# A change to a kernel

A Trainium2 kernel in Tile. Each change is traced through the code before it is run; then its result is given, and at the end why.

## The inputs

From the reference program:

~~~python
D_MODEL = 2048
BATCH = 1
SEQ = 256
DEPTH = 1
HEAD_DIM = 128
ATTN_Q_HEADS = 16
ATTN_KV_HEADS = 4
ATTN_GROUP = ATTN_Q_HEADS // ATTN_KV_HEADS
IDX_HEADS = 16
IDX_DIM = 64
TOPK_MAX = 256
Q_BLOCK = 128
RET_HEADS = 8
RET_QK_DIM = 128
RET_V_DIM = 256
RET_CHUNK = 128
ROPE_BASE = 10000.0
D_FF = 4 * D_MODEL
EPS = 1e-6
ATTN_W = ATTN_Q_HEADS * HEAD_DIM
KV_W = ATTN_KV_HEADS * HEAD_DIM
IDX_Q_W = IDX_HEADS * IDX_DIM
RET_QK_W = RET_HEADS * RET_QK_DIM
RET_V_W = RET_HEADS * RET_V_DIM
IN_SPLITS = (ATTN_W, KV_W, KV_W, IDX_Q_W, IDX_DIM, IDX_HEADS,
             RET_QK_W, RET_QK_W, RET_V_W, RET_V_W, D_MODEL, D_MODEL)
D_IN = ATTN_W + 2 * KV_W + IDX_Q_W + IDX_DIM + IDX_HEADS + 2 * RET_QK_W + 2 * RET_V_W + 2 * D_MODEL
kernel_name = "hybrid_dsa_retention_gated_block"
_drawn_inputs = setup_inputs
def setup_inputs(seed: int = 0) -> dict:
    key = jax.random.key(seed)
    ks = jax.random.split(key, 14)
    def w(k, shape, fan_in):
        return jax.random.normal(k, shape, jnp.float32) * fan_in ** -0.5
    def gain(k, shape):
        return 1.0 + 0.02 * jax.random.normal(k, shape, jnp.float32)
    return {
        "x": jax.random.normal(ks[0], (BATCH, SEQ, D_MODEL), jnp.float32),
        "ln1_g": gain(ks[1], (DEPTH, D_MODEL)),
        "w_in": w(ks[2], (DEPTH, D_MODEL, D_IN), D_MODEL),
        "q_norm_g": gain(ks[3], (DEPTH, HEAD_DIM)),
        "k_norm_g": gain(ks[4], (DEPTH, HEAD_DIM)),
        "ret_gn_g": gain(ks[5], (DEPTH, RET_V_W)),
        "ret_gn_b": 0.02 * jax.random.normal(ks[6], (DEPTH, RET_V_W), jnp.float32),
        "w_up_attn": w(ks[7], (DEPTH, ATTN_W, D_MODEL), ATTN_W),
        "w_up_ret": w(ks[8], (DEPTH, RET_V_W, D_MODEL), RET_V_W),
        "w_out": w(ks[9], (DEPTH, D_MODEL, D_MODEL), D_MODEL),
        "ln2_g": gain(ks[10], (DEPTH, D_MODEL)),
        "w_ff1": w(ks[11], (DEPTH, D_MODEL, D_FF), D_MODEL),
        "w_ff2": w(ks[12], (DEPTH, D_FF, D_MODEL), D_FF),
    }
def setup_inputs(seed=0):
    import zlib
    import numpy as np
    out = dict(_drawn_inputs(seed))
    spreads = {}
    factors = {'ln1_g': 2.672,
     'q_norm_g': 8.0,
     'k_norm_g': 8.0,
     'ret_gn_g': 8.0,
     'ret_gn_b': 8.0,
     'ln2_g': 9.87}
    for name, (base, spread) in spreads.items():
        noise = np.random.default_rng([zlib.crc32(name.encode()), seed]).standard_normal(out[name].shape)
        drawn = base * np.exp(spread * noise) if base else spread * noise
        out[name] = __import__('jax').numpy.asarray(drawn.astype(out[name].dtype))
    for name, factor in factors.items():
        out[name] = (out[name] * factor).astype(out[name].dtype)
    return out
~~~

## The kernel

This version passes the check below. Parts that the changes do not touch are left out, as marked.

~~~python
import math
from contextlib import ExitStack
import numpy as np
import concourse.bass as bass
import concourse.tile as tile
from concourse import mybir
from concourse._compat import with_exitstack
F32 = mybir.dt.float32
F32R = mybir.dt.float32r
I32 = mybir.dt.int32
AF = mybir.ActivationFunctionType
ALU = mybir.AluOpType
AX = mybir.AxisListType
P = 128
D = 2048
S = 256
T = S // P
DK = D // P
BN = 512
HD = 128
NKV = 4
GRP = 4
IH = 16
ID = 64
RH = 8
RD = 128
RV = 256
DFF = 4 * D
KC, HC = 4, 2
FG = 8
NG = DFF // (FG * P)
TOPK = min(256, S // 4)
EPS = 1e-6
BIG = 1e30
GONE = -3e38
OFF_AQ, OFF_AK, OFF_AV, OFF_IQ = 0, 2048, 2560, 3072
OFF_RQ, OFF_RK, OFF_RV, OFF_RG, OFF_GA, OFF_GB = 4176, 5200, 6224, 8272, 10320, 12368
IN = 368
IW = 3 * IN
C_ID = 0
C_CM = 128
C_DEC = 256
C_END = 2304
def constants():
    f = np.float32
    c = np.zeros((P, C_END), f)
    c[:, C_ID:C_ID + P] = np.eye(P, dtype=f)
    i = np.arange(P)
    c[:, C_CM:C_CM + P] = np.where(i[None, :] <= i[:, None], f(-BIG), f(-2 * BIG))
    lg = np.log(1.0 - np.exp2(-5.0 - np.arange(RH))).astype(f)
    diff = (i[None, :] - i[:, None]).astype(f)
    for h in range(RH):
        own, far = (np.exp((lg[h] * d).astype(np.float64)).astype(f) for d in (np.maximum(diff, 0), diff + f(P)))
        d = C_DEC + 2 * h * P
        c[:, d:d + P], c[:, d + P:d + 2 * P] = np.where(diff >= 0, own, f(0)), far
    inv = (10000.0 ** (-np.arange(0, RD, 2, dtype=np.float64) / RD)).astype(f)
    ang = (np.arange(S, dtype=f)[:, None] * inv[None, :]).astype(f).astype(np.float64)
    cos, sin = np.cos(ang).astype(f), np.sin(ang).astype(f)
    tab = np.zeros((P, 2, T, 2, RD), f)
    for k, sc in enumerate((f(1), f(RD ** -0.5))):
        for t in range(T):
            cs, sn = cos[t * P:(t + 1) * P] * sc, sin[t * P:(t + 1) * P] * sc
            tab[:, k, t, 0] = np.concatenate([cs, cs], 1)
            tab[:, k, t, 1] = np.concatenate([-sn, sn], 1)
    return c, tab.reshape(P, -1)
def stream():
    b = []
    def cols(key, off, n):
        b.extend(((key, i), "w_in", 0, DK, off + i * BN, BN) for i in range(n))
# ... lines 70 to 92 left out
HK = DK // 2
QUARTERS = {"A": (0, 0), "B": (0, 1), "C": (HK, 1), "D": (HK, 0)}
X11, X12, X22, G5, G6, G3, G7, X21 = 0, 1, 2, 3, 4, 5, 6, 6
PRODUCTS = ((X11, "A"), (G5, "A"), (G7, "B"), (G3, "C"), (G6, "C"), (X12, "D"), (X22, "D"))
ORDER = (0, 1, 3, 2, 4, 5, 6)
SUMS = {3: ("A", "B", 0), 6: ("A", "B", 1), 9: ("B", "C", 0), 12: ("B", "C", 1),
        15: ("C", "A", 0), 18: ("C", "A", 1), 22: ("D", "C", 0), 25: ("D", "C", 1)}
F2_HALVES = (1, 0)
def merged(g):
    f = iter([("F2", g - 1, i, h, s) for i in range(D // BN) for h in F2_HALVES for s in range(KC // HC)])
    out = []
    for n, p in enumerate(ORDER):
        for h in range(HK // KC):
            out += [("Q", g, n, h, s) for s in range(KC // HC)]
            if g > 1 or (n, h) > (0, 0):
                out.append(next(f))
        if p == 4:
            out.append(next(f))
    return out + list(f)
PAIR = (("UR", 0), ("UR", 1))
PARTS = ((0, 1, 2), (3,))
BESIDE = {"GA": "UA", "GB": "RG"}
def beside(key, u):
    f = iter([((BESIDE[key], 2 * u + i), h, s) for i in (1, 0) for h in range(DK // KC) for s in range(KC // HC)])
    begin = (key, u) == ("GA", 0)
    out = [next(f) for _ in range(4 if begin else 0)]
    for n, p in enumerate(ORDER):
        for h in range(HK // KC):
            out += [("Q", (key, u), n, h, s) for s in range(KC // HC)]
            if not begin or 2 * n + h not in (0, 10, 13):
                out.append(next(f))
        if p == 4:
            out.append(next(f))
    return out + list(f)
@with_exitstack
def block_kernel(ctx, tc, cst, rot, xt, gains, w, x, ret_gn_g, ret_gn_b, out):
    nc = tc.nc
    x, out = x[0], out[0]
    cp = ctx.enter_context(tc.tile_pool(name="cp", bufs=1))
    wp = ctx.enter_context(tc.tile_pool(name="wp", bufs=1))
    rp = ctx.enter_context(tc.tile_pool(name="rp", bufs=1, side="right"))
    sp = ctx.enter_context(tc.tile_pool(name="sp", bufs=1, side="right"))
    px = ctx.enter_context(tc.tile_pool(name="px", bufs=1, side="right"))
    ap = [ctx.enter_context(tc.tile_pool(name="a0", bufs=1)), tc.alloc_tile_pool(name="a1", bufs=1, reuse_waits="tile")]
    ep = tc.alloc_tile_pool(name="ep", bufs=1, side="right", reuse_waits="tile")
    dp = ctx.enter_context(tc.tile_pool(name="dp", bufs=1, space=bass.MemoryType.DRAM))
    PS = {}
    def banks(**n):
        for pool in reversed(list(PS.values())):
            pool.release()
        PS.clear()
        for name, bufs in n.items():
            PS[name] = tc.alloc_tile_pool(name=name + str(len(uid)), bufs=bufs, space=bass.MemoryType.PSUM, reuse_waits="tile")
        uid.append(0)
    uid = [0]
    ONE = dict(pm=4, pt=2, pa=2)
    TWO = dict(pf=4, pq=3, pt=1)
    THREE = dict(pt=1, pq=3, pf=4)
    banks(**ONE)
    W_NORM, W_SOFT, W_GN = 3, 5, 7
    n_stg, n_mid, n_sm = 8, {"ep": 12, "e4": 20}, 24
    late = {"ep": ep, "stg": ep}
    n_stage = [0]
    def nm(s):
        uid[0] += 1
        return f"{s}_{uid[0]}"
    def stage(shape=(P, BN)):
        n_stage[0] += 1
        pool, bufs = (late["stg"], 2) if n_stage[0] % 4 == 0 and "stg" in late else (sp, n_stg - 2)
        return pool.tile(list(shape), F32, tag="stg", name=nm("stg"), bufs=bufs)
    def mid(shape, dtype=F32):
        return late["ep"].tile(list(shape), dtype, tag="mid", name=nm("mid"), bufs=n_mid[late["ep"].name])
    def small(w):
        return sp.tile([P, w], F32, tag="small", name=nm("small"), bufs=n_sm)
    def psum_t():
        return PS["pt"].tile([P, BN], F32, tag="pt", name=nm("pt"))
    def psum_a():
        return PS["pa"].tile([P, BN], F32, tag="pa", name=nm("pa"))
    def act_pair(slot):
        a = ap[slot].tile([P, DK, 2, S], F32R, tag="act", name=nm("act"))
        return a[:, :, 0, :], a[:, :, 1, :], a
    work = []
    def step():
        for g in list(work):
            if next(g, work) is work:
                work.remove(g)
    def drain():
        while work:
            step()
    gT = cp.tile([P, 2 * DK + 2], F32, name="gT")
    nc.scalar.dma_start(gT, gains)
    g1, g2 = gT[:, 0:DK], gT[:, DK:2 * DK]
    gq, gk = gT[:, 2 * DK:2 * DK + 1], gT[:, 2 * DK + 1:2 * DK + 2]
    xts = px.tile([P, DK, S], F32, tag="big2", name="xts")
    nc.scalar.dma_start(xts[:, :1, :], xt[:, :1, :])
    xsb = [stage() for _ in range(T * 4)]
    csb = cp.tile([P, C_DEC], F32, name="csb")
    ident = csb[:, C_ID:C_ID + P]
    cmk = csb[:, C_CM:C_CM + P]
    warm = cp.tile([P, P], F32, name="warm")
    nc.vector.memset(warm, 0.0)
    wps = psum_a()
    for _ in range(11):
        nc.tensor.matmul(wps[:, :P], warm, warm, start=True, stop=True)
    wout = small(8)
    nc.scalar.activation(wout, warm[:, :8], AF.Copy)
    nc.vector.memset(warm, 1.0)
    at, B, use, off = {}, {}, [], 0
    for key, name, _, nk, _, n in stream():
        B[key] = (nk, n)
        for h in range(nk // KC):
            at[key, h] = (w[off:off + KC * P * n].rearrange("(p c n) -> p c n", p=P, c=KC), n)
            if name != "w_ff2" and key[0] not in QUARTERS and key[0] not in BESIDE.values() and key not in PAIR:
                use += [(z, h, s) for s in range(KC // HC) for z in {("AK", 0): (), ("I", 0): (("AK", 0), key)}.get(key, (key,))]
            off += KC * P * n
        if key == ("RG", 3):
            use += [z for gate in BESIDE for u in range(2) for z in beside(gate, u)]
# ... lines 210 to 214 left out
    def tile_of(item):
        if item[0] == "Q":
            return (PRODUCTS[ORDER[item[2]]][1], item[1], item[3]), 0
        if item[0] == "F2":
            return item[:4], 0
        return item[0], item[1]
    def sum_of(item):
        if item[0] == "Q":
            one = SUMS.get(4 * item[2] + 2 * item[3] + item[4])
            if one:
                return [((x, item[1], one[2]), 0) for x in one[:2]]
        return []
# ... lines 227 to 239 left out
    def ring(key):
        return key[0][0] in BESIDE.values() or (key[0][0] == "F2" and key[0][1] < NG - 1)
    LOAD_AHEAD, SPLIT_AHEAD = 8, 2
    HT = KC // HC
    XROWS = (3, 5, 6, 7)
    def load(i):
# ... lines 246 to 250 left out
        else:
            pool, tag, bufs = rp, "raw", 4
            if key[0][0] in QUARTERS:
                phase = type(key[0][1])
                quarter[phase] = quarter.get(phase, 0) + 1
                if (quarter[phase] - 1) % 6 >= 4:
                    pool, tag, bufs = late["f2"], "rawb", 2
            r = raws[key] = pool.tile([P, KC, BN], F32, tag=tag, name=nm("raw"), bufs=bufs)
        if i >= 2 * DK // KC:
            nc.sync.dma_start(r[:, :, :n], src)
        elif i % 2:
            (one, n0), k = at[loads[i - 1]], i // 2 * KC
            pieces = ((0, 1), (1, 1), (2, 2)) if i == 1 else ((0, 2), (2, 2))
            for c0, c in pieces:
                if k + c0:
# ... lines 266 to 273 left out
    def split(i):
        item = use[i]
        key, h = tile_of(item), item[-1]
        raw, n = raws[key], at[key][1]
        if sum_of(item):
            one, two = (raws[z] for z in sum_of(item))
            nc.vector.tensor_tensor(one, one, two, op=ALU.add)
        pool, bufs = wp, 3
        if i % 4 == 3 and "f1" in late and (late["f1_to"] is None or i < late["f1_to"]):
            pool, bufs = late["f1"], 1
            fourth.add(i)
        hi = pool.tile([P, HC, BN], F32R, tag="whi", name=nm("whi"), bufs=bufs)
        lo = pool.tile([P, HC, BN], F32R, tag="wlo", name=nm("wlo"), bufs=bufs)
        for c0, nk in ((0, 1), (1, 1)) if i < 4 else ((0, HC),):
            src = raw[:, h * HC + c0:h * HC + c0 + nk, :n]
            a, b = hi[:, c0:c0 + nk, :n], lo[:, c0:c0 + nk, :n]
            nc.scalar.activation(a, src, AF.Copy)
            nc.vector.tensor_tensor(b, src, a.bitcast(F32), op=ALU.subtract)
        parts[i] = (hi, lo)
    def room(i):
        return not ring(loads[i]) or second_w[0] - n_second[0] // HT < 2
    def depth(i):
        j = i + (3 - i) % 4
        return SPLIT_AHEAD + (j in fourth or (j == i + 3 and "f1" in late and (late["f1_to"] is None or j < late["f1_to"])))
    def ahead(i):
        for _ in range(2):
            while next_load[0] < len(loads) and first_use[next_load[0]] <= i + LOAD_AHEAD and room(next_load[0]):
                load(next_load[0])
                next_load[0] += 1
            while next_split[0] < min(len(use), i + depth(i) + 1):
                n_second[0] += ring(tile_of(use[next_split[0]]))
                split(next_split[0])
                next_split[0] += 1
    def weights(what):
        i = now[0]
        assert use[i] == what, (use[i], what)
        now[0] += 1
        ahead(i)
        return parts.pop(i)
    def run_block(key, act, before=None, ps=None, k0=0, k1=None):
        nk, n = B[key]
        ps = ps or [PS["pm"].tile([P, BN], F32, tag="pm", name=nm("pm")) for _ in range(T)]
        for k in range(k0, k1 or nk):
            if k % HC == 0:
                ws = weights((key, k // KC, k % KC // HC))
            if before:
                before(k)
            step()
            products(ps, [p[:, :n] for p in (ws[0][:, k % HC], ws[1][:, k % HC])], [act(k, t) for t in range(T)], k == 0, k == nk - 1)
        return [p[:, :n] for p in ps]
    def products(ps, ws, xs, first, last, skip=False):
        hi, lo = ws
        for p, (h, l) in zip(ps, xs):
            d = p[:, :hi.shape[-1]]
            nc.tensor.matmul(d, h, hi, start=first, stop=False, skip_group_check=skip)
            nc.tensor.matmul(d, h, lo, start=False, stop=False, skip_group_check=skip)
            nc.tensor.matmul(d, l, hi, start=False, stop=last, skip_group_check=skip)
    def of(a):
        return lambda k, t: tuple(z[:, k, t * P:(t + 1) * P] for z in a[:2])
    def rsqrt(v, n, mul):
        a, y, u = small(n), small(n), small(n)
        nc.vector.tensor_scalar(a, v, mul, EPS, op0=ALU.mult, op1=ALU.add)
        nc.vector.tensor_scalar(y.bitcast(I32), a.bitcast(I32), -0.5, float(0x5F3759DF), op0=ALU.mult, op1=ALU.add)
        for _ in range(3):
            nc.vector.tensor_tensor(u, y, y, op=ALU.mult)
            nc.vector.scalar_tensor_tensor(u, u, -0.5, a, op0=ALU.mult, op1=ALU.mult)
            nc.vector.scalar_tensor_tensor(y, u, 1.5, y, op0=ALU.add, op1=ALU.mult)
        return y
    def split_into(act, k0, nk, t, ps):
        src = ps.rearrange("p (c i) -> p c i", c=nk)
        hi = act[0][:, k0:k0 + nk, t * P:(t + 1) * P]
        lo = act[1][:, k0:k0 + nk, t * P:(t + 1) * P]
        nc.scalar.activation(hi, src, AF.Copy)
        nc.vector.tensor_tensor(lo, src, hi.bitcast(F32), op=ALU.subtract)
    def transpose_in(act, k0, t, src, wait=2):
        for _ in range(wait):
            yield
        ps = psum_t()
        for c in range(4):
            nc.tensor.transpose(ps[:, c * P:(c + 1) * P], src[:, c * P:(c + 1) * P], ident)
        split_into(act, k0, 4, t, ps)
    hT = act_pair(0)
    ss1 = small(T * 4)
    def prepare(k):
        for c in range(k + 2 if k else 0, min(k + 3, DK)):
            g, src = g1[:, c:c + 1], xts[:, c, :]
            nc.scalar.activation(hT[0][:, c, :], src, AF.Copy, scale=g)
            nc.vector.scalar_tensor_tensor(hT[1][:, c, :], src, g, hT[0][:, c, :].bitcast(F32),
                                           op0=ALU.mult, op1=ALU.subtract)
    def squares(k):
        if k == 6:
            nc.sync.dma_start(csb, cst[:, :C_DEC])
        for i in {8: (0, 1), 10: (2, 3), 11: (4, 5), 13: (6, 7)}.get(k, ()):
            nc.scalar.activation(xsb[i], xsb[i], AF.Square, accum_out=ss1[:, i:i + 1])
    psK, psI = ([PS["pm"].tile([P, BN], F32, tag="pm", name=nm("pm")) for _ in range(T)] for _ in range(2))
    for k in range(0, DK, HC):
        run_block(("AK", 0), of(hT), before=lambda c: (prepare(c), squares(c)), ps=psK, k0=k, k1=k + HC)
        psI = run_block(("I", 0), of(hT), ps=psI, k0=k, k1=k + HC)
    ss = small(T)
    nc.vector.tensor_reduce(ss, ss1.rearrange("p (t i) -> p t i", t=T), axis=AX.X, op=ALU.add)
    r1 = cp.tile([P, T], F32, name="r1")
    nc.vector.tensor_copy(r1, rsqrt(ss, T, 1.0 / D))
    rows = [r1[:, t:t + 1] for t in range(T)]
    rho = cp.tile([P, 1], F32, name="rho")
    nc.vector.reciprocal(rho, rows[0])
    nc.vector.tensor_tensor(rho, rho, rows[1], op=ALU.mult)
    def evict(dst, ps, t, func=AF.Copy):
        nc.scalar.activation(dst, ps, func, scale=rows[t])
    def evicted(ps, t):
        a = stage()
        evict(a, ps, t)
        return a
    def head_squares(ps):
        hs = small(4 * T)
        for t in range(T):
            sq = stage()
            for h in range(4):
                c = slice(h * HD, (h + 1) * HD)
                nc.scalar.activation(sq[:, c], ps[t][:, c], AF.Square, scale=rows[t], accum_out=hs[:, 4 * t + h:4 * t + h + 1])
        return hs
    def scaled_heads(ps, hs):
        r = rsqrt(hs, 4 * T, 1.0 / HD)
        for t in range(T):
            z = r[:, 4 * t:4 * t + 4]
            late["scaled_r"] = nc.vector.tensor_scalar(z, z, rows[t], None, op0=ALU.mult).ins
        yield
        normed = []
        for t in range(T):
            a = stage()
            for h in range(4):
                c = slice(h * HD, (h + 1) * HD)
                nc.scalar.activation(a[:, c], ps[t][:, c], AF.Copy, scale=r[:, 4 * t + h:4 * t + h + 1])
            normed.append(a)
        return normed
    def row_heads(tiles):
        hs = small(4 * T)
        for t, a in enumerate(tiles):
            sq = stage()
            nc.scalar.activation(sq, a, AF.Square)
            nc.vector.tensor_reduce(hs[:, 4 * t:4 * t + 4], sq.rearrange("p (h d) -> p h d", h=4), axis=AX.X, op=ALU.add)
# ... lines 414 to 420 left out
    def heads_T(norm, dsts, g, wait):
        tiles = yield from norm
        for _ in range(wait):
            yield
        for t, a in enumerate(tiles):
            pst = psum_t()
            for h in range(4):
                nc.tensor.transpose(pst[:, h * P:(h + 1) * P], a[:, h * P:(h + 1) * P], ident)
            pst, dst = pst.rearrange("p (h i) -> p h i", h=4), dsts[t]
            if isinstance(dst, list):
                nc.scalar.activation(dst[0], pst, AF.Copy, scale=g)
                nc.vector.scalar_tensor_tensor(dst[1], pst, g, dst[0].bitcast(F32), op0=ALU.mult, op1=ALU.subtract)
            else:
                nc.scalar.activation(dst, pst, AF.Copy, scale=g)
            yield
    kT = ep.tile([P, NKV, S], F32, tag="kT", name="kT")
    vv = px.tile([P, 2, T, NKV * HD], F32R, tag="big2", name="vv")
    work.append(heads_T(row_heads([evicted(psK[t], t) for t in range(T)]), [kT[:, :, t * P:(t + 1) * P] for t in range(T)], gk, 2 * W_NORM))
    iqs = ep.tile([P, T, IW], F32, tag="big", name="iqs")
    for i in range(3):
        ps = run_block(("I", i), of(hT)) if i else psI
        for t in range(T):
            evict(iqs[:, t, i * IN:(i + 1) * IN], ps[t], t)
    mb = []
    def indexer():
        ik2 = mid([P, T, 2, ID])
        iw = cp.tile([P, T, IH], F32, name="iw")
        nc.vector.tensor_copy(ik2, iqs[:, :, IH * ID:IH * ID + ID].unsqueeze(2).to_broadcast([P, T, 2, ID]))
        nc.vector.tensor_scalar(iw, iqs[:, :, IH * ID + ID:IW], IH ** -0.5, None, op0=ALU.mult)
        iqT = ep.tile([P, IH // 2, S], F32, tag="a1", name="iqT")
        ikT = mid([P, S])
        yield
        for c in range(0, IH // 2, 2):
            ps = psum_t()
            for a in range(2):
                for t in range(T):
                    nc.tensor.transpose(ps[:, (2 * a + t) * P:(2 * a + t + 1) * P], iqs[:, t, (c + a) * P:(c + a + 1) * P], ident)
            nc.scalar.activation(iqT[:, c:c + 2, :], ps.rearrange("p (a s) -> p a s", a=2), AF.Copy)
            yield
        ps = psum_t()
        for t in range(T):
            nc.tensor.transpose(ps[:, t * P:(t + 1) * P], ik2[:, t].rearrange("p a b -> p (a b)"), ident)
        nc.vector.tensor_copy(ikT, ps[:, :S])
        yield
        yield
        def logits(t, h0):
            n = (t + 1) * P
            per = BN // n
            banks = [z() for z in (psum_a, psum_t) for _ in range(2)]
            for a in range(2 * per):
                for e in range(2):
                    c = a % per * n
                    nc.tensor.matmul(banks[a // per * 2 + e][:, c:c + n],
                                     iqT[e * ID:(e + 1) * ID, h0 // 2 + a, t * P:(t + 1) * P],
                                     ikT[e * ID:(e + 1) * ID, :n], start=True, stop=True)
            rl = [stage() for _ in banks]
            for r, b in zip(rl, banks):
                nc.scalar.activation(r, b, AF.Relu)
            return [rl[a // per * 2 + e][:, a % per * n:(a % per + 1) * n] for a in range(2 * per) for e in range(2)]
        sc = [mid([P, (t + 1) * P]) for t in range(T)]
        for t, h0 in ((0, 0), (1, 0), (1, IH // 2)):
            heads = logits(t, h0)
            yield
            for h, src in enumerate(heads, h0):
                if h == 0:
                    nc.vector.tensor_scalar(sc[t], src, iw[:, t, h:h + 1], None, op0=ALU.mult)
                else:
                    nc.vector.scalar_tensor_tensor(sc[t], src, iw[:, t, h:h + 1], sc[t], op0=ALU.mult, op1=ALU.add)
                if h % 4 == 3:
# ... lines 490 to 502 left out
        for t in range(T):
            n = (t + 1) * P
            m = ep.tile([P, n], F32, tag=f"mb{t}", name=f"mb{t}")
# ... lines 506 to 518 left out
    def attend(j, ps, hs):
        qT = [mid([P, GRP, P]), [mid([P, GRP, P], F32R) for _ in range(2)]]
        yield
        yield from heads_T(scaled_heads(ps, hs), qT, gq, W_NORM + (j == 0))
        for t in range(T):
            work.append(attend_tile(j, t, qT[t]))
    def attend_tile(j, t, qT):
        while len(mb) < T:
            yield
        if "keys" not in late:
            keys = late["keys"] = ep.tile([P, 2, NKV, S], F32R, tag="a1", name="keys")
            nc.scalar.activation(keys[:, 0], kT, AF.Copy)
            with tc.issue_after(late["scaled_r"]):
                nc.vector.tensor_tensor(keys[:, 1], kT, keys[:, 0].bitcast(F32), op=ALU.subtract)
            yield
        keys = late["keys"]
        n = (t + 1) * P
        per = BN // n
        mx, sm = small(GRP), small(GRP)
        scs = []
        for h0 in range(0, GRP, per):
            s = mid([P, per, n])
            ps = psum_a()
            for a in range(per):
                d = ps[:, a * n:(a + 1) * n]
                if t:
                    products([d], [keys[:, z, j, :] for z in range(2)], [[z[:, h0 + a, :] for z in qT]], True, True)
                else:
                    nc.tensor.matmul(d, qT[:, h0 + a, :], kT[:, j, :n], start=True, stop=True)
            nc.vector.tensor_tensor(s, ps.rearrange("p (a s) -> p a s", a=per),
                                    mb[t].unsqueeze(1).to_broadcast([P, per, n]), op=ALU.add)
            m, z = mx[:, h0:h0 + per], sm[:, h0:h0 + per]
            nc.vector.tensor_reduce(m, s, axis=AX.X, op=ALU.max)
            nc.vector.tensor_scalar(m, m, -scale, None, op0=ALU.mult)
            for a in range(per):
                nc.scalar.activation(s[:, a, :], s[:, a, :], AF.Exp, bias=m[:, a:a + 1], scale=scale,
                                     accum_out=z[:, a:a + 1])
            nc.vector.reciprocal(z, z)
            nc.vector.tensor_tensor(s, s, z.unsqueeze(2).to_broadcast([P, per, n]), op=ALU.mult)
            scs.append(s)
            yield
        for _ in range(W_SOFT):
            yield
        pTs = []
        for c in range(t + 1):
            ps = psum_t()
            for h in range(GRP):
                nc.tensor.transpose(ps[:, h * P:(h + 1) * P], scs[h // per][:, h % per, c * P:(c + 1) * P], ident)
            pT = [mid([P, BN], F32R) for _ in range(2)]
            nc.scalar.activation(pT[0], ps, AF.Copy)
            nc.vector.tensor_tensor(pT[1], ps, pT[0].bitcast(F32), op=ALU.subtract)
            pTs.append(pT)
            yield
        yield
        po = psum_a()
        for c, pT in enumerate(pTs):
            products([po], pT, [tuple(vv[:, a, c, j * HD:(j + 1) * HD] for a in range(2))], c == 0, c == t)
        split_into(oT, GRP * j, GRP, t, po)
    for j in range(NKV):
        ps = run_block(("AQ", j), of(hT))
        hs = head_squares(ps)
        if j:
            drain()
        work.append(attend(j, ps, hs))
    rqkd = dp.tile([P, 2, 2, T, BN], F32, name="rqkd")
    mgd, sgbd, sgd = (dp.tile([P, T, D], F32, name=z) for z in ("mgd", "sgbd", "sgd"))
    late["n_rot"] = late["scaled"] = 0
    def rotated(a, t, which, i):
        last = (which, i) == (1, 1)
        for _ in range(6 if which == i == 0 else 2 * t if last else 0):
            yield
        b, c = stage(), stage()
        av, cv = (z.rearrange("p (h s d) -> p h s d", h=4, s=2) for z in (a, c))
        tb = late["rtab"][:, which, t]
        nc.vector.tensor_tensor(b.rearrange("p (h d) -> p h d", h=4), a.rearrange("p (h d) -> p h d", h=4),
                                tb[:, 0].unsqueeze(1).to_broadcast([P, 4, RD]), op=ALU.mult)
        yield
        for s in range(2):
            nc.vector.tensor_tensor(cv[:, :, s, :], av[:, :, 1 - s, :],
                                    tb[:, 1, s * 64:(s + 1) * 64].unsqueeze(1).to_broadcast([P, 4, 64]), op=ALU.mult)
        late["n_rot"] += last
        yield
        nc.vector.tensor_tensor(b, b, c, op=ALU.add)
        yield
        for _ in range(3):
            yield
        pst = psum_t()
        for h in range(4):
            nc.tensor.transpose(pst[:, h * P:(h + 1) * P], b[:, h * P:(h + 1) * P], ident)
        nc.scalar.activation(c, pst, AF.Copy)
        nc.gpsimd.dma_start(rqkd[:, which, i, t], c)
    def forms_h():
        diag, ps = stage((P, P)), psum_t()
        nc.vector.tensor_scalar(diag, ident, rho, None, op0=ALU.mult)
        nc.tensor.matmul(ps[:, :P], warm, diag, start=True, stop=True)
        ratio = e2.tile([P, P], F32, name="ratio")
        nc.scalar.activation(ratio, ps[:, :P], AF.Copy)
        yield
        X2 = late["X2"] = gp.tile([P, 2, HK, P], F32, tag="g3", name="X2")
        X1, tmp = (e2.tile([P, HK, P], F32, name=nm("X1")) for _ in range(2))
        def whole(d, t, half):
            hi, lo = (hT[a][:, half * HK:half * HK + HK, t * P:(t + 1) * P].bitcast(F32) for a in range(2))
            nc.vector.tensor_tensor(d, hi, lo, op=ALU.add)
        def put(g, d, a, b):
            nc.vector.tensor_tensor(d, a, b, op=ALU.subtract)
            nc.scalar.activation(g[0], d, AF.Copy)
            yield
            nc.vector.tensor_tensor(g[1], d, g[0].bitcast(F32), op=ALU.subtract)
            for _ in range(5):
                yield
        for half in range(2):
            whole(X2[:, half], 1, half)
            yield
            for q in range(0, HK, 4):
                z = X2[:, half, q:q + 4]
                nc.vector.tensor_tensor(z, z, ratio.unsqueeze(1).to_broadcast([P, 4, P]), op=ALU.mult)
                yield
        late["X2 made"] = True
        whole(X1, 0, 0)
        for _ in range(2):
            yield
        yield from put([G[:, 2, a] for a in range(2)], tmp, X2[:, 0], X1)
        yield from put([G[:, 0, a] for a in range(2)], tmp, X2[:, 0], X2[:, 1])
        yield from put([G[:, 1, a] for a in range(2)], X1, X1, tmp)
        whole(tmp, 0, 1)
        for _ in range(2):
            yield
        while late["scaled"] < 4:
            yield
        late["G3"] = gp.tile([P, 2, HK, P], F32R, tag="g3", name="G3")
        yield from put([late["G3"][:, a] for a in range(2)], tmp, tmp, X1)
        late["forms"] = True
    def scaled(b):
        assert late["X2 made"]
        late["scaled"] = b + 1
        z = late["X2"][:, b // 2, b % 2 * 4:b % 2 * 4 + 4]
        hi, lo = (hT[a][:, 4 * b:4 * b + 4, P:] for a in range(2))
        nc.scalar.activation(hi, z, AF.Copy)
        nc.vector.tensor_tensor(lo, z, hi.bitcast(F32), op=ALU.subtract)
    for which, key in ((0, "RQ"), (1, "RK")):
        for i in range(2):
            last = (which, i) == (1, 0)
            ps = run_block((key, i), of(hT), before=(lambda k: scaled(k // 4 - 1) if k in (4, 8, 12) else None) if last else None)
            if which == i == 0:
                drain()
                ep.release()
                gp = tc.alloc_tile_pool(name="gp", bufs=1, reuse_waits="tile")
                spare = [gp.tile([P, HC, BN], F32R, tag=z, name="spare_" + z) for z in ("whi", "wlo")]
                G = gp.tile([P, 3, 2, HK, P], F32R, name="G")
                late["stg"] = e2 = tc.alloc_tile_pool(name="e2", bufs=1, side="right", reuse_waits="tile")
                del late["stg"]
                late["rtab"] = e2.tile([P, 2, T, 2, RD], F32, name="rtab")
                late["rawc"] = px.tile([P, 2, KC, BN], F32, tag="big2", name="rawc")
                nc.gpsimd.dma_start(late["rtab"].rearrange("p a b c d -> p (a b c d)"), rot)
            for t in range(T):
                work.append(rotated(evicted(ps[t], t), t, which, i))
            if which == i == 0:
                work.append(forms_h())
            if last:
                scaled(3)
                rows[1] = rows[0]
# ... lines 680 to 683 left out
    def form_h(f, k):
        if f == G3:
            return tuple(late["G3"][:, a, k, :] for a in range(2))
        if f >= G5:
            f -= f > G3
            return tuple(G[:, f - G5, a, k, :] for a in range(2))
        t, k0 = {X11: (0, 0), X12: (0, HK), X22: (1, HK)}[f]
        return tuple(hT[a][:, k0 + k, t * P:(t + 1) * P] for a in range(2))
    def first(item, b, e, form, put):
        _, g, n, h, s = item
# ... lines 694 to 698 left out
        if own:
            b[p] = PS["pq"].tile([P, BN], F32, tag="pq", name=nm("pq"))
# ... lines 701 to 706 left out
        if p in (0, 1, 2):
            e[p] = stage()
            nc.scalar.activation(e[p], b[p], AF.Copy)
        elif p == 4:
            e["u"] = stage()
            add(e["u"], b[2], e[0], ALU.subtract)
            add(e[2], e["u"], e[2], ALU.subtract)
# ... lines 714 to 721 left out
    def branch(item, act):
        (_, i), h, s = item
        ws = weights(item)
        step()
        if (h, s) == (0, 0):
            acc[i] = [PS["pf"].tile([P, BN], F32, tag="pf", name=nm("pf")) for _ in range(T)]
        for c in range(HC):
            k = h * KC + s * HC + c
            products(acc[i], (ws[0][:, c], ws[1][:, c]), [act(k, t) for t in range(T)], k == 0, k == DK - 1)
    def gated(u, done, ready):
        for t, i in list(ready):
            if done[i] == DK // HC:
                z = ready.pop((t, i))
                nc.vector.tensor_tensor(z, acc[2 * u + i][t], z, op=ALU.mult)
                nc.gpsimd.dma_start(mgd[:, t, (2 * u + i) * BN:(2 * u + i + 1) * BN], z)
    def silu(i):
        for t in range(T):
            z = stage()
            evict(z, acc[i][t], t, AF.Sigmoid)
            nc.vector.scalar_tensor_tensor(z, acc[i][t], rows[t], z, op0=ALU.mult, op1=ALU.mult)
            nc.gpsimd.dma_start(sgd[:, t, i * BN:(i + 1) * BN], z)
    for gate, u in ((z, u) for z in BESIDE for u in range(2)):
        b, e, ready, done = {}, {}, {}, [0, 0]
        def put(*ys):
            for (t, i), z, src in ys:
                evict(z, src, t, AF.Sigmoid)
                if gate == "GA":
                    ready[t, i] = z
                else:
                    nc.gpsimd.dma_start(sgbd[:, t, (2 * u + i) * BN:(2 * u + i + 1) * BN], z)
        for item in beside(gate, u):
            if item[0] == "Q":
                if "f2" not in late:
                    while late["n_rot"] < T or "forms" not in late:
                        step()
                    e2.release()
                    late["f2"] = e3 = tc.alloc_tile_pool(name="e3", bufs=1, side="right", reuse_waits="tile")
                first(item, b, e, form_h, put)
            else:
                branch(item, of(oT if gate == "GA" else hT))
                i = item[0][1] - 2 * u
                done[i] += 1
# ... lines 764 to 774 left out
    late["ep"] = late["stg"] = e4 = tc.alloc_tile_pool(name="e4", bufs=1, side="right", reuse_waits="tile")
    rqT = e4.tile([P, RH, S], F32, tag="rqT", name="rqT")
    rk = px.tile([P, RH * (S + 2 * P)], F32, tag="big2", name="rk")
    rkT = rk[:, :RH * S].rearrange("p (h s) -> p h s", h=RH)
    dec = rk[:, RH * S:].rearrange("p (h z i) -> p h z i", h=RH, z=2)
    def split_pair(dst, src):
        nc.scalar.activation(dst[0], src, AF.Copy)
        nc.vector.tensor_tensor(dst[1], src, dst[0].bitcast(F32), op=ALU.subtract)
    def decayed(j, am):
        h0 = 2 * j
        for _ in range(16 if j == 0 else 1):
            yield
        psA = [psum_a() for _ in range(T)]
        for t, ps in enumerate(psA):
            n = S - t * P
            for a in range(2):
                nc.tensor.matmul(ps[:, a * n:(a + 1) * n], rkT[:, h0 + a, t * P:(t + 1) * P], rqT[:, h0 + a, t * P:], start=True, stop=True)
        for t, ps in enumerate(psA):
            w = T - t
            z = stage()[:, :2 * w * P]
            four = lambda y: y.rearrange("p (a z i) -> p a z i", a=2, z=w)
            nc.vector.tensor_tensor(four(z), four(ps[:, :2 * w * P]), dec[:, h0:h0 + 2, :w], op=ALU.mult)
            split_pair(am[t], z)
    def retain(j, gb, rv, sg, am):
        for _ in range(2):
            yield
        ys = []
        for t in range(T):
            psy = psum_a()
            for a in range(2):
                c = slice(a * RV, (a + 1) * RV)
                for u in range(t + 1):
                    m = slice((a * (T - u) + t - u) * P, (a * (T - u) + t - u + 1) * P)
                    products([psy[:, c]], [v[:, c] for v in rv[u]], [[z[:, m] for z in am[u]]], u == 0, u == t)
            y = stage()
            nc.scalar.activation(y, psy, AF.Copy)
            ys.append(y)
            yield
        yield from normed(j, ys, gb, sg)
    def normed(j, ys, gb, sg):
# ... lines 815 to 826 left out
        for t in range(T):
# ... lines 828 to 835 left out
            nc.vector.tensor_tensor(y, y, sg[t], op=ALU.mult)
            work.append(transpose_in(rT, 4 * j, t, y, W_GN))
    for j in range(4):
        if j < 2:
            i = j
            for t in range(T):
                for which, dst in enumerate((rqT, rkT)):
                    nc.gpsimd.dma_start(dst[:, 4 * i:4 * i + 4, t * P:(t + 1) * P], rqkd[:, which, i, t].rearrange("p (h s) -> p h s", h=4))
            nc.gpsimd.dma_start(dec[:, 4 * i:4 * i + 4], cst[:, C_DEC + 8 * i * P:C_DEC + 8 * (i + 1) * P].rearrange("p (h z d) -> p h z d", h=4, z=2))
        gb, sg = [], []
        for src in (ret_gn_g, ret_gn_b):
            g = mid([P, BN])
            nc.gpsimd.dma_start(g, src[:, j * BN:(j + 1) * BN].to_broadcast([P, BN]))
            gb.append(g)
        for t in range(T):
            z = mid([P, BN])
            nc.gpsimd.dma_start(z, sgd[:, t, j * BN:(j + 1) * BN])
            sg.append(z)
        am = [[mid([P, BN], F32R) for _ in range(2)]]
# ... lines 855 to 867 left out
    def gates(i):
        ms = [mid([P, BN]) for _ in range(T)]
        for t, m in enumerate(ms):
            nc.gpsimd.dma_start(m, mgd[:, t, i * BN:(i + 1) * BN])
            nc.gpsimd.dma_start(sgb[:, t, i * BN:(i + 1) * BN], sgbd[:, t, i * BN:(i + 1) * BN])
        return ms
    for _, i in PAIR:
        if pair:
            sgb = px.tile([P, T, D], F32, tag="big2", name="sgb")
# ... lines 877 to 879 left out
    for i in range(4):
        ms = mss[i] if i in pair else gates(i)
        ps = run_block(("UR", i), of(rT), ps=pair.get(i), k0=len(PARTS[0]) * KC if i in pair else 0)
        for t, m in enumerate(ms):
            g = sgb[:, t, i * BN:(i + 1) * BN]
# ... lines 885 to 887 left out
    x2 = px.tile([P, T, D], F32, tag="big2", name="x2")
# ... lines 889 to 894 left out
    late["f1"] = ctx.enter_context(tc.tile_pool(name="f1", bufs=1, reuse_waits="tile"))
    late["f2"] = ctx.enter_context(tc.tile_pool(name="f2", bufs=1, side="right", reuse_waits="tile"))
    late["stg"] = late["f2"]
    sums = dp.tile([P, T, D], F32, name="sums")
    ss2 = cp.tile([P, T * 4], F32, name="ss2")
    xf = late["f1"].tile([P, 2, len(PRODUCTS), HK, P], F32R, tag="xf", name="xf")
    xr = [late["f2"].tile([P, T, HK, P], F32, tag="rawb", name=nm("xr"), bufs=2) for _ in range(2)]
    def both(i, src, n=1, cols=slice(None)):
        hi, lo = (xf[:, a, i:i + n, cols, :] for a in range(2))
        nc.scalar.activation(hi, src, AF.Copy)
        nc.vector.tensor_tensor(lo, src, hi.bitcast(F32), op=ALU.subtract)
    def next_norm(i):
        xs = []
        for t in range(T):
            a = stage()
            nc.scalar.activation(a, x2[:, t, i * BN:(i + 1) * BN], AF.Copy, scale=rs[:, t:t + 1])
            xs.append(a)
        yield
        half, c0 = divmod(4 * i, HK)
        for k in range(0, 4, 2):
            ps = psum_t()
            for c in range(2):
                for t in range(T):
                    nc.tensor.transpose(ps[:, (2 * c + t) * P:(2 * c + t + 1) * P], xs[t][:, (k + c) * P:(k + c + 1) * P], ident)
            for c in range(2):
                nc.scalar.activation(xr[half][:, :, c0 + k + c, :], ps[:, c * S:(c + 1) * S].rearrange("p (t s) -> p t s", t=T),
                                     AF.Copy, scale=g2[:, 4 * i + k + c:4 * i + k + c + 1])
            yield
        for t in range(T):
            both(((X11, X21), (X12, X22))[half][t], xr[half][:, t:t + 1, c0:c0 + 4, :], 1, slice(c0, c0 + 4))
    def forms():
        late["rawc"] = px.tile([P, 2, KC, BN], F32, tag="big2", name="rawc")
# ... lines 927 to 930 left out
        for _ in range(5):
# ... lines 932 to 934 left out
        for _ in range(5):
# ... lines 936 to 938 left out
        for _ in range(5):
# ... lines 940 to 942 left out
    for i in range(4):
        ps = run_block(("O", i), of(mT))
        for t in range(T):
            z = x2[:, t, i * BN:(i + 1) * BN]
            nc.vector.tensor_tensor(z, ps[t], z, op=ALU.add)
            junk = stage()
            nc.scalar.activation(junk, z, AF.Square, accum_out=ss2[:, 4 * t + i:4 * t + i + 1])
            nc.scalar.dma_start(sums[:, t, i * BN:(i + 1) * BN], z)
        if i == 2:
            ss = small(T)
            nc.vector.tensor_reduce(ss, ss2.rearrange("p (t i) -> p t i", t=T)[:, :, :3], axis=AX.X, op=ALU.add)
            rs = cp.tile([P, T], F32, name="rs")
# ... lines 955 to 959 left out
    q2 = cp.tile([P, T], F32, name="q2")
    def norm_end():
        yield from next_norm(3)
        yield from forms()
        ss = small(T)
        nc.vector.tensor_reduce(ss, ss2.rearrange("p (t i) -> p t i", t=T), axis=AX.X, op=ALU.add)
        rec = small(T)
        nc.vector.reciprocal(rec, rs)
        nc.vector.tensor_tensor(rec, rec, rsqrt(ss, T, 1.0 / D), op=ALU.mult)
        nc.vector.tensor_tensor(q2, rec, rec, op=ALU.mult)
    work.append(norm_end())
    def squared(y, src):
        nc.scalar.activation(y, src, AF.Relu)
        nc.scalar.activation(y, y, AF.Square)
        return y
    def put(*new):
        for (t, i), z, src in new:
            ys[t, i] = squared(z, src)
        for (t, i), _, _ in new:
            hidden(g, t, i)
    def form(f, k):
        return tuple(xf[:, a, f, k, :] for a in range(2))
    def hidden(g, t, i):
        work.append(transpose_in([z[:, g % 2 * FG:] for z in hid[:2]], 4 * i, t, ys.pop((t, i))))
    blocks = ((X11, X21), (X12, X22))
    ys = {}
    for i in (1, 0):
        ps = run_block(("F1", i), lambda k, t: form(blocks[k // HK][t], k % HK))
        for t in range(T):
            ys[t, i] = squared(stage(), ps[t])
            if i:
                hidden(0, t, i)
# ... lines 992 to 996 left out
    def last_block(ws, h, s):
# ... lines 998 to 1002 left out
        for t, cols, items in ends:
            ps, z = (z[t][:, cols] for z in (acc[i], acc["x", i]))
            if cols.start:
                ps = PS["pq"].tile([P, BN], F32, tag="pq", name=nm("pq"))[:, cols]
# ... lines 1007 to 1013 left out
    def second(item):
        _, g, i, h, s = item
        ws = weights(item)
        step()
        if (h, s) == (F2_HALVES[0], 0):
            acc[i] = [PS["pf"].tile([P, BN], F32, tag="pf", name=nm("pf")) for _ in range(T)]
            if g == NG - 1:
                acc["x", i] = [stage() for _ in range(T)]
                for t in range(T):
                    nc.sync.dma_start(acc["x", i][t], sums[:, t, i * BN:(i + 1) * BN])
# ... lines 1024 to 1031 left out
        if (h, s) == (F2_HALVES[-1], HT - 1):
            for t in range(T):
                if g < NG - 1:
                    z = late["f2"].tile([P, BN], F32, tag="ev", name=nm("ev"), bufs=2)
                    nc.scalar.activation(z, ps[t], AF.Copy, scale=q2[:, t:t + 1])
                    nc.gpsimd.dma_start(sums[:, t, i * BN:(i + 1) * BN], z, accum_op=ALU.add)
                else:
                    z = acc["x", i][t]
                    nc.vector.scalar_tensor_tensor(z, ps[t], q2[:, t:t + 1], z, op0=ALU.mult, op1=ALU.add)
# ... lines 1041 to 1043 left out
    for g in range(1, NG):
        b, e = {}, {}
        for item in merged(g):
            if item[0] == "F2":
                second(item)
            else:
                first(item, b, e, form, put)
    while now[0] < len(use):
        second(use[now[0]])
    banks()
_INS = ["x", "ret_gn_g", "ret_gn_b"]
_OUTS = [((1, S, D), "float32")]
def kernel(**inputs):
# ... lines 1057 to 1062 left out
    tiles = []
    for _, name, k0, nk, c0, n in stream():
# ... lines 1065 to 1069 left out
    for name, a in named:
        a = np.ascontiguousarray(a)
        arrays[f"in_{name}_dram"] = a
        args.append(nc.dram_tensor(f"in_{name}_dram", a.shape, mybir.dt.from_np(a.dtype), kind="ExternalInput").ap())
    for i, (shape, dtype) in enumerate(_OUTS):
        dt = mybir.dt.from_np(np.dtype(dtype))
        args.append(nc.dram_tensor(f"out_{i}_dram", shape, dt, kind="ExternalOutput").ap())
    with tile.TileContext(nc) as tc:
# ... lines 1078 to 1082 left out
~~~

## The check

Each version is built for the chip and then run in the instruction-level simulator with its race detector on. The run must end, and the outputs must be finite and agree with the reference within bounds. A version can fail by a data race, a semaphore race, a deadlock, NaN or inf, wrong values, a read of memory that it has not written, or a refusal by the build. The simulator fills memory that was never written with NaN and refuses most reads of bytes that still belong to an earlier tile. Tile gives a tile its slot at its first write; tiles of one tag take their slots in the order in which the code first writes them, while other ready work may be reordered; a deadlock over slots is found when the kernel is built. The race detector takes semaphore waits and drains, with what follows from them, as order. Queue order serves between TensorE's matmuls and transposes, except in the row-tile case below; on another engine it does not order a compute instruction's write after an earlier compute instruction's read, whatever the distance. It also counts as data races, when nothing orders them, two engines on one PSUM bank and 32-partition quadrant, reads included; two matmuls from different row tiles of one tiling mode into one bank and quadrant; and two Pool instructions in which different Q7 cores both read or both write the same 16 partitions, the cores being counted from each operand's start partition. A wait on an engine's compute instruction covers its earlier compute instructions. Most reads of SBUF or PSUM bytes last written under another tensor's name are refused, padding included.

## Change 1, to the kernel above

~~~diff
--- before.py
+++ after.py
@@ -8,6 +8,7 @@
 F32 = mybir.dt.float32
 F32R = mybir.dt.float32r
 I32 = mybir.dt.int32
+U16 = mybir.dt.uint16
 AF = mybir.ActivationFunctionType
 ALU = mybir.AluOpType
 AX = mybir.AxisListType
@@ -149,7 +150,7 @@
     TWO = dict(pf=4, pq=3, pt=1)
     THREE = dict(pt=1, pq=3, pf=4)
     banks(**ONE)
-    W_NORM, W_SOFT, W_GN = 3, 5, 7
+    W_NORM, W_SOFT, W_GN, W_CROSS = 3, 5, 7, 8
     n_stg, n_mid, n_sm = 8, {"ep": 12, "e4": 20}, 24
     late = {"ep": ep, "stg": ep}
     n_stage = [0]
@@ -345,6 +346,10 @@
         lo = act[1][:, k0:k0 + nk, t * P:(t + 1) * P]
         nc.scalar.activation(hi, src, AF.Copy)
         nc.vector.tensor_tensor(lo, src, hi.bitcast(F32), op=ALU.subtract)
+    def interleaved(a):
+        return a.bitcast(U16).rearrange("p (j h) -> p h j", h=2)
+    def planes(a):
+        return a.bitcast(U16).rearrange("p (h j) -> p h j", h=2)
     def transpose_in(act, k0, t, src, wait=2):
         for _ in range(wait):
             yield
@@ -602,11 +607,14 @@
         yield
         for _ in range(3):
             yield
-        pst = psum_t()
-        for h in range(4):
-            nc.tensor.transpose(pst[:, h * P:(h + 1) * P], b[:, h * P:(h + 1) * P], ident)
-        nc.scalar.activation(c, pst, AF.Copy)
-        nc.gpsimd.dma_start(rqkd[:, which, i, t], c)
+        halves, turned = stage(), stage()
+        nc.scalar.activation(planes(halves), interleaved(b), AF.Copy)
+        nc.scalar.dma_start_transpose(turned.bitcast(U16).rearrange("p (c r) -> p c r", r=P), halves.bitcast(U16))
+        for _ in range(W_CROSS):
+            yield
+        z = stage()
+        nc.scalar.activation(interleaved(z), planes(turned), AF.Copy)
+        nc.gpsimd.dma_start(rqkd[:, which, i, t], z)
     def forms_h():
         diag, ps = stage((P, P)), psum_t()
         nc.vector.tensor_scalar(diag, ident, rho, None, op0=ALU.mult)
~~~

### Trace

1. Diff, in order.
 - `U16` is a new dtype name.
 - `W_CROSS = 8` is a new wait count, in scheduling steps.
 - `interleaved` and `planes` are two uint16 views of a `[128, 512]` fp32 tile. Both have shape `[128, 2, 512]`.
 - In `rotated`, the PE transpose into `pt` and its eviction to `c` are replaced. A ScalarE copy writes `halves`, a DMA transpose writes `turned`, eight yields follow, and a ScalarE copy writes `z`, which is sent to `rqkd`. This takes three new `stage()` tiles of tag `stg` per generator and one fewer `pt` tile. `c` now dies at `b += c`.

2. Do the views move the right bits? `b` as uint16 is 1024 elements per partition, with element 2j+h being half h of word j. `interleaved(b)[p,h,j]` reads it and `planes(halves)` stores it at h*512+j. Per the Trainium skill on ScalarE, compute is FP32 internally. Every uint16 value is below 2^24, so convert-in and convert-out keep the integer. Func is Copy with no scale, so the bits survive.

3. Is the transpose index right? The input is `[128, 1024]` u16 and the output view is `p (c r)` with r=128, so c=8. Taking out[p,c,r] = in[r, c*128+p], with c = 4h+head, `turned` at h*512+head*128+r holds half h of b[r, head*128+p]. The last copy puts it in word head*128+r of `z`. That equals the old layout of `pst`, head by head. First trip (h=0, head=0) and last (h=1, head=3, c=7) both agree.

4. Is the DMA transpose legal? It is issued from the ACT queue, which is HWDGE. The destination is SBUF, the elements are 2 bytes and 128 partitions is a multiple of 16. The page on DMA transpose lists "2-byte (bf16, fp16)". uint16 has the same width, but how the builder treats that name is not shown. There is one issuing queue, so two transposing streams do not arise from the printed lines. Other transposing DMAs are not visible in the printed code. The data path `halves` → `turned` → `z` consists of tracked tile accesses, so each read waits for its writer. Both fill all 1024 halfwords, so no unwritten byte is read.

5. How many `stg` slots exist here? `stage()` takes from `late["stg"]` only when that key exists. After block RQ,0 the code runs `late["stg"] = e2 = ...` and then `del late["stg"]`. The next assignment is the one for `e4`, far later. So every `stage()` in this phase goes to `sp` with `bufs = n_stg - 2` = 6.

6. Schedule of the first pair, (which,i) = (0,0). After `drain()`, `evicted` writes a0 and a1, and the generators are appended. Block RQ,1 has 16 k-tiles and calls `step()` once per k, giving steps 1 to 16.
 - Steps 1-6: `for _ in range(6 ...)` yields. `forms_h` writes and reads `diag` in step 1, after which it is dead.
 - Step 7: b0, b1 are written.
 - Step 8: c0, c1 are written. a0 and a1 have their last reads there. The peak is a0, a1, b0, b1, c0 = 5.
 - Step 9: `b += c`. c0 and c1 are dead now.
 - Steps 10-12: three yields.
 - Step 13: halves0, turned0, halves1, turned1. b and halves die here. Peak: b0, b1, halves0, turned0, then b1, turned0, halves1, turned1, so 4. The first `W_CROSS` yield is in this step.
 - Steps 14-20: yields two to eight.
 - Step 21: z0, z1 are written and turned0, turned1 have their last reads.

7. Does step 21 come before the next pair needs slots? Block RQ,1 ends at step 16. Then `evicted(ps[t], t)` writes a0', a1'. Live: turned0, turned1, a0', a1' = 4. The (0,1) pair has no leading yields: the expression `6 if which==i==0 else 2 * t if last else 0` gives 0.
 - Step 17 (RK,0, k=0): b0', b1' are written. Live: turned0, turned1, a0', a1', b0', b1' = 6. All six slots are taken.
 - Step 18: generator t=0 writes `cv[:, :, 0, :]`, the first write of c0'. It is a seventh tile.

8. Can one of the six be released before c0'?
 - a0' is read by that same instruction and again for s=1, which writes c0' too.
 - a1' is read by the c1' writes, whose slot comes after that of c0'.
 - b0' is read by `b += c`, which needs c0'. b1' needs c1'.
 - turned0 and turned1 are read only by the copies that write z0 and z1, first written at step 21, later in the code than c0'.
 Tiles of one tag are first written in code order, so z0 cannot take a slot ahead of c0', and z0 would need a free slot anyway. No reordering of ready work frees anything. The wait is circular.

9. Recheck against the old code: at step 13 the old generator wrote only into the existing `c` and sent it off by DMA. Nothing was held waiting for a later new `stg` tile, so at step 18 the live set was a0', a1', b0', b1', c0' = 5, within 6. The count is consistent with the passing version.

10. Is `step()` called anywhere that would advance the first pair sooner? Between steps 16 and 18 only `run_block` calls it. The `drain()` in this loop belongs to `which == i == 0` alone. `scaled` runs as `before` only at k = 4, 8, 12, after step 18. Lines 680 to 683 are left out, but the printed order shows them after the `if last:` part, beyond this point.

11. Remaining places. `late["n_rot"] += last` still precedes the crossing, and `rtab` is not read afterwards, so `e2.release()` has no new reader. `e3` does not feed `stg`. Later pairs could meet similar pressure, along with the `stage()` calls in `first`, whose body is partly left out. That no longer matters.

12. Weighing. The values, layout and ordering of the new path hold up. The certain fault is the slot cycle on tag `stg` at step 18: seven tiles live in code order against six slots, on every schedule, found when the kernel is built. An earlier refusal of the uint16 transpose or its 3-D output view is possible but nothing printed supports it. The forecast is a deadlock over slots.

Verdict before the run: it deadlocks (chance of passing: 4 in 100).

### Result

The version deadlocked.

~~~text
DeadlockException: Deadlock detected!
Tile rk_5490 (needed by I-5495, InstDMACopy from kernel.py::852) is waiting for a slot of tag 'big2' of pool 'px' (bufs=1); all of that tag's slots are held by rawc_2453.
Tile stg_485_2652 (needed by I-2663, InstTensorTensor from kernel.py::602) is waiting for a slot of tag 'stg' of pool 'sp' (bufs=6); all of that tag's slots are held by stg_472_2601, stg_474_2605, stg_477_2638, stg_478_2640, stg_484_2651, stg_486_2654.
Tile whi_565_3102 (needed by I-3104, InstActivation from kernel.py::291) is waiting for a slot of tag 'whi' of pool 'gp' (bufs=1); all of that tag's slots are held by whi_551_3020.
Tile raw_625_3396 (needed by I-3397, InstDMACopy from kernel.py::261) is waiting for a slot of tag 'raw' of pool 'rp' (bufs=4); all of that tag's slots are held by raw_533_2921, raw_538_2955, raw_541_2973, raw_548_3013.
Tile whi_557_3041 (needed by I-3043, InstActivation from kernel.py::291) is waiting for a slot of tag 'whi' of pool 'wp' (bufs=3); all of that tag's slots are held by whi_539_2957, whi_542_2975, whi_549_3016.
If the tiles on a line above must be live at the same time, raise bufs= for their tag or give some of them another tag.
  line 1085, in kernel: with tile.TileContext(nc) as tc:
~~~

## Trying a fix

Steps 7 and 8 found it: stg_485_2652 is c0' at line 602, and the six holders of 'sp' (bufs=6) are both turned, a0', a1', b0', b1'. The crossing must finish without another `stg` tile; b and c are free to carry it.

~~~diff
--- before.py
+++ after.py
@@ -608,12 +608,10 @@
         for _ in range(3):
             yield
-        halves, turned = stage(), stage()
-        nc.scalar.activation(planes(halves), interleaved(b), AF.Copy)
-        nc.scalar.dma_start_transpose(turned.bitcast(U16).rearrange("p (c r) -> p c r", r=P), halves.bitcast(U16))
+        nc.scalar.activation(planes(c), interleaved(b), AF.Copy)
+        nc.scalar.dma_start_transpose(b.bitcast(U16).rearrange("p (c r) -> p c r", r=P), c.bitcast(U16))
         for _ in range(W_CROSS):
             yield
-        z = stage()
-        nc.scalar.activation(interleaved(z), planes(turned), AF.Copy)
-        nc.gpsimd.dma_start(rqkd[:, which, i, t], z)
+        nc.scalar.activation(interleaved(c), planes(b), AF.Copy)
+        nc.gpsimd.dma_start(rqkd[:, which, i, t], c)
     def forms_h():
         diag, ps = stage((P, P)), psum_t()
~~~

After c, a generator takes no further `stg` tile, so old b and c are always released without a younger tile. At step 17 four old tiles and a0', a1' fill six slots, and b0' merely waits. A new pair alone needs at most six. Reusing b and c adds write-after-read waits, which Tile tracks. The main risk is a fault the deadlock hid: the uint16 transpose or its 3-D index order has not yet run. Chance of passing: 72 in 100.

The patched version passed the check.

The run confirms that the deadlock is gone and that the transpose now builds and gives right values in the simulator; the patched version was not run on a chip. The patch cures the fault and keeps the crossing for all four pairs. `b` and `c` stay held through the eight yields, so step 17's b0' has to wait for one of them; that wait ends, because their last uses need no later `stg` tile. No hunk was run alone.

## Why change 1 failed

By the checker's description, tiles of one tag are first written in code order. A generator that keeps one `stg` tile until it can write a younger one therefore depends on every first write between them. Before the change, `c` was each generator's last `stg` tile: the eviction wrote into it and the store released it. A later pair could wait for slots but never be waited for.

On a chip. The build stops while the instructions are being ordered, so no program exists and nothing reaches a chip.

The trace in hindsight. The forecast was right. Steps 5 to 8 decided it: six slots, step 13 for `turned`, step 21 for `z`, and the seventh tile c0' at step 18. Step 9's old count of five at step 18 also holds. The failing run does not test the doubts of steps 2 and 3, since the build stopped. The patched version keeps `planes`, `interleaved` and the uint16 `dma_start_transpose` for all four pairs. Its pass settles that the builder accepts them and that the simulated outputs are within bounds. Step 10 noted the left-out lines after `if last:`; the finding does not rest on them.

To carry over. When a change to interleaved generators holds a tile across added yields and then needs a new tile of the same tag, count the live tiles at each later first write of that tag, next pair included, against its bufs. Where the count is over, ask whether some holder can be released without that write or a later one of the tag. If none can, it is a deadlock; if one can, as in the patch, the write only waits.
